# Pooling mixer, matrix LSTM and squared-ReLU MLPs over 1024 tokens

A Trainium2 kernel in raw Bass, and a series of changes to it. Each change is traced through the code, then its result is given.

The kernel runs two residual blocks over two halves of 512 tokens: a windowed pooling mixer and an eight-head matrix LSTM, each followed by a squared-ReLU MLP. The sync engine streams weight blocks into two `raw` slots, the scalar and vector engines split each block into `w_hi` and `w_lo`, and the tensor engine forms every weight product in three passes into four PSUM banks. `group_done` counts finished groups, and `evac_s` counts the reads by the scalar or vector engine that free a bank. GPSIMD runs the residual and norm chains 1 to 6 in the background, while the first and the last chain run on the vector engine with the scalar engine moving the data. Semaphores order the engines, and several buffers are views of others: `relu` is `kw` and `prob`, `band_consts` lies in `cols`, and `x_tok` reads `y`.

## The inputs

The reference program's inputs, by name, type and shape:

~~~text
x: float32 [1, 1024, 1024]
mix_pre_g: float32 [2, 1024]
mix_post_g: float32 [2, 1024]
ffn_pre_g: float32 [2, 1024]
ffn_post_g: float32 [2, 1024]
pool_w: float32 [1, 4, 256, 256]
pool_b: float32 [1, 1024]
pool_scale: float32 [1, 1024]
mlstm_w_in: float32 [1, 1024, 4112]
mlstm_conv_w: float32 [1, 4, 2048]
mlstm_conv_b: float32 [1, 2048]
mlstm_i_bias: float32 [1, 8]
mlstm_f_bias: float32 [1, 8]
mlstm_head_norm_w: float32 [1, 1024]
mlstm_w_out: float32 [1, 1024, 1024]
mlp_w1: float32 [2, 1024, 4096]
mlp_w2: float32 [2, 4096, 1024]
~~~

## The kernel

This version passes the check below. Parts that the changes do not touch are left out, as marked.

~~~python
from contextlib import ExitStack
import numpy as np
import concourse.bass as bass
from concourse import mybir
ALU = mybir.AluOpType
ACT = mybir.ActivationFunctionType
F32 = mybir.dt.float32
F32R = mybir.dt.float32r
RADD = bass.bass_isa.ReduceOp.add
P = 128
D = 1024
SEQ = 1024
HALVES = 2
T = SEQ // HALVES
KT = D // P
D_FF = 4 * D
HEADS = 8
HEAD_DIM = D // HEADS
TAPS = 4
LC = 128
CPH = T // LC
WINDOWS = (2, 4, 8, 16)
GROUP = D // len(WINDOWS)
HALO = 16
EPS = 1e-6
KSCALE = HEAD_DIM ** -0.5
NEG = -1e30
BLK = 8 * P
FT = 4
W1_BLOCKS = FT
W2_BLOCKS = KT // 2
CHUNK_BLOCKS = W1_BLOCKS + W2_BLOCKS
CHUNKS = D_FF // (FT * P)
POOL_BLOCKS = 2
HEAD_BLOCKS = 4
GATE_ROW_F = 32
D_POOL = 0
D_MLP = (POOL_BLOCKS, POOL_BLOCKS + CHUNKS * CHUNK_BLOCKS + 1 + HEADS * HEAD_BLOCKS + 2 * W2_BLOCKS)
D_GATE = D_MLP[0] + CHUNKS * CHUNK_BLOCKS
D_HEAD = D_GATE + 1
D_OUT = D_HEAD + HEADS * HEAD_BLOCKS
DRAM_BLOCKS = D_MLP[1] + CHUNKS * CHUNK_BLOCKS
RAW = 2
SPLIT = 2
BANKS = 4
STEPS = HALVES * HEADS
V_MIX_PRE, V_MIX_POST, V_FFN_PRE, V_FFN_POST = 0, 16, 32, 48
V_POOL_B, V_POOL_S = 64, 72
V_CONV_W, V_CONV_B = 80, 144
V_HEAD_NORM, V_GATE_B = 160, 168
VECS = 169
C_IDENT, C_MASK = 0, P
CONSTS = P + T
NW = len(WINDOWS)
B_SELF, B_NEXT, B_FIRST = 0, NW * P, NW * (P + HALO)
BANDS = NW * (P + 2 * HALO)
MLP_INTERLUDES = {
# ... lines 58 to 62 left out
LSTM_NORM_STEPS = (2, 5, 11, 14)
SECOND_POOL = ("W3 W4 W5 W6 W7 G0 G1 G2 G3 S0 S1 S2 S3 S4 S5 G4 G5 S6 S7 G6 G7").split()
# ... lines 65 to 73 left out
def heads_out(j):
    return j // FT - 1 if j > FT and j % FT == 1 else None
def plan():
# ... lines 77 to 85 left out
    def block_ends():
        p["block_end"].append(len(p["evac"]))
    def pool():
        for b in range(POOL_BLOCKS):
            block(("pool", b), D_POOL + b)
# ... lines 91 to 95 left out
    def mlp(layer, half):
        for c in range(CHUNKS):
            for f in range(W1_BLOCKS):
                block(("w1", layer, half, c, f), D_MLP[layer] + c * CHUNK_BLOCKS + f)
                group(("w1", layer, half, c, f), "act")
                block_ends()
            for b in range(W2_BLOCKS):
                block(("w2", layer, half, c, b), D_MLP[layer] + c * CHUNK_BLOCKS + W1_BLOCKS + b)
                for d in range(2):
                    group(("w2", layer, half, c, 2 * b + d), "dve")
                block_ends()
# ... lines 107 to 130 left out
class OwnSteps:
    def __init__(self, engine, sem):
        self.engine, self.sem, self.n, self.loop = engine, sem, 0, 0
    def begin(self, ins):
        self.n += 1
        ins.then_inc(self.sem, 1)
        return self.n
    def end(self, n):
        self.engine.wait_ge(self.sem, n + self.loop)
    def finish(self, ins):
        self.end(self.begin(ins))
    def repeat(self, i, per):
        self.loop = i * per
        self.start, self.per = self.n, per
    def repeated(self, times):
        assert self.n - self.start == self.per, (self.n - self.start, self.per)
        self.n, self.loop = self.start + self.per * times, 0
def build(nc, x_in, x_tokens, weights, vecs_in, consts_in, bands_in, out):
    plan_ = plan()
    BLOCK, DRAM, GROUPS, EVAC, BLOCK_END = (
        plan_["block"], plan_["dram"], plan_["group"], plan_["evac"], plan_["block_end"])
    NB = len(DRAM)
    with ExitStack() as ctx:
        def sb(name, shape, dt=F32):
            return ctx.enter_context(nc.sbuf_tensor(name, shape, dt))
        def psum(name, shape):
            return ctx.enter_context(nc.psum_tensor(name, shape, F32))
        def sem(name):
            return ctx.enter_context(nc.semaphore(name))
# ... lines 160 to 195 left out
        state = sb("state", [P, HEADS, HEAD_DIM + 1])
        mid = sb("mid", [P, CPH - 1, HEAD_DIM + 1])
        rows = sb("rows", [P, T])
        cols = sb("cols", [P, 2, CPH, P])
        small = sb("small", [P, 8, CPH])
        zrow = sb("zrow", [HEADS, LC])
        m_run = sb("m_run", [HEADS, STEPS])
        relu = [kw, prob]
        parts = [inter_b[:, 0, :], inter_b[:, 1, :]]
        squares = [qs[:, :], vT[:, :], kT[:, :], oT[:, 0, :], oT[:, 1, :], hnorm[:, :],
                   craw[:, 0, 0:T], craw[:, 1, 0:T]]
        token_sq = mx_b[:, :, :].rearrange("p a t -> p (a t)")
        x_halo = qT[:, :, :].rearrange("p a t -> p (a t)")
        ssq = sb("ssq", [P, 2, HALVES * CPH])
        rs = sb("rs", [P, HALVES * CPH])
        band_consts = cols[:, :, :, :].rearrange("p h c r -> p (h c r)")[:, 0:BANDS]
        self_band = [kw[:, :], prob[:, :], sq[:, :], acc[:, :]]
        next_band = [win[:, i // CPH, (i % CPH) * NW * HALO:(i % CPH + 1) * NW * HALO] for i in range(HALVES * CPH)]
        def x_tok(half, c):
            if half == 1 and c < 0:
                return x_halo
            return y[half][:, 2 * c:2 * c + 2, :].rearrange("p a t -> p (a t)")
        bank = [psum(f"bank{i}", [P, T]) for i in range(BANKS)]
        core = [psum(f"core{i}", [P, T]) for i in range(4)]
        x_scratch = nc.dram_tensor("x_scratch", [HALVES, KT, P, T], F32).ap()
        row_scratch = nc.dram_tensor("row_scratch", [HALVES, 2, HEADS, T], F32).ap()
# ... lines 222 to 241 left out
        evac_s = {"dve": sem("evac_dve"), "act": sem("evac_act")}
        hid_ready = sem("hidden_ready")
        hn_ready = sem("hn_ready")
        pooled_ready = sem("pooled_ready")
        acc_ready = sem("acc_ready")
        tot_ready = sem("total_ready")
        std_ready = sem("std_ready")
        rstd_ready = sem("rstd_ready")
        xold_landed = {w: [sem(f"xold_landed_{w}{i}") for i in range(2)] for w in ("act", "pool")}
        xold_used = sem("xold_used")
        xnew_ready = sem("xnew_ready")
        stored = {w: sem(f"x_stored_{w}") for w in ("act", "pool")}
        out_stored = {w: sem(f"out_stored_{w}") for w in ("act", "pool")}
        dve_own = sem("dve_own")
        act_own = sem("act_own")
        pool_own = sem("pool_own")
        craw_ready = sem("craw_ready")
        conv_ready = sem("conv_ready")
        qk_ready = sem("qk_ready")
        gate_z = sem("gate_z")
        gate_l = sem("gate_l")
        gate_args = sem("gate_args")
        gate_exp = sem("gate_exp")
        gate_rows = sem("gate_rows")
        gate_cols = sem("gate_cols")
        gate_cols_ready = sem("gate_cols_ready")
        rows_stored = sem("rows_stored")
        bcast_landed = [sem(f"bcast_landed{i}") for i in range(2)]
        mm_ready = sem("masked_max_ready")
# ... lines 271 to 287 left out
        CHAINS = [
# ... lines 289 to 297 left out
        CHAIN = {key: n for n, (key, *_) in enumerate(CHAINS)}
        LAST_GROUP = {
# ... lines 300 to 304 left out
        NORM_POST = (0, 2, 4, 6, 8, 10, 12, 13)
        NORM_PRE = (1, 3, 5, 7, 9, 11)
        NORMS = 14
        FOREGROUND = (0, 1, 13)
        BACKGROUND = 2
        EVACS = {"act": W1_BLOCKS, "dve": KT}
        def evacuated(eng, key, add=0):
            who, count = EVAC[GROUPS[key]]
            eng.wait_ge(evac_s[who], count + add)
        def hid_tile(layer, half, c):
            per = CHUNKS * FT
            if layer == "lstm":
                return 2 * per + FT * c
            return (2 * per + STEPS if layer else 0) + half * per + FT * c
        @block.sync
        def _(sp):
# ... lines 321 to 328 left out
            def mlp(layer, half):
                for a, b, what in segments(layer, half):
                    n0 = BLOCK["w1", layer, half, a, 0]
                    if b - a > 1:
                        with sp.Fori(0, b - a) as i:
                            for k in range(CHUNK_BLOCKS):
                                at = i * CHUNK_BLOCKS + (DRAM[n0] + k)
                                load(n0 + k, weights[bass.ds(at, 1), :, :].rearrange("o p f -> (o p) f"),
                                     i * CHUNK_BLOCKS)
                    else:
                        loads(n0, n0 + CHUNK_BLOCKS)
            loads(0, POOL_BLOCKS)
            mlp(0, 0)
            mlp(0, 1)
            loads(BLOCK["gate", 0], BLOCK["w1", 1, 0, 0, 0])
            mlp(1, 0)
            mlp(1, 1)
        @block.tensor
        def _(pe):
            def split_ready(n, add=0):
                pe.wait_ge(hi_ready, n + 1 + add)
                pe.wait_ge(lo_ready, n + 1 + add)
            def bank_free(g, i=0):
                if g >= BANKS:
                    who, count = EVAC[g - BANKS]
                    pe.wait_ge(evac_s[who], count + i * EVACS[who])
            def sum_squares(n, tiles=range(KT)):
                for k in tiles:
                    at = KT * FOREGROUND.index(n) + k
                    pe.wait_ge(sq_ready, at + 1)
                    nc.tensor.matmul(core[3][:, :], ones[:, :], squares[k],
                                     start=(k == 0), stop=(k == KT - 1)).then_inc(sq_summed, 1)
            def three_passes(g, slot, cols_of, hi, lo, tiles, before=None):
                n, o = len(tiles), bank[g % BANKS][:, :]
                for k, t in enumerate(tiles):
                    if before:
                        before(k)
                    c = cols_of(k)
                    a, b = w_hi[:, slot, c:c + P], w_lo[:, slot, c:c + P]
                    nc.tensor.matmul(o, a, hi[:, t, :], start=(k == 0), stop=False)
                    nc.tensor.matmul(o, a, lo[:, t, :], start=False, stop=False)
                    last = nc.tensor.matmul(o, b, hi[:, t, :], start=False, stop=(k == n - 1))
                last.then_inc(group_done, 1)
            def window_tile(half, k):
                w, at = k // 2, KT * half + k
                o = core[at % 3]
                if at >= 3:
                    pe.wait_ge(pooled_ready, at - 2)
                for c in range(CPH):
                    i = half * CPH + c
                    pe.wait_ge(bands_ready, i + 1)
                    f = slice(k * P, (k + 1) * P)
                    last = nc.tensor.matmul(o[:, c * LC:(c + 1) * LC], x_tok(half, c)[:, f],
                                            self_band[c][:, w * P:(w + 1) * P],
                                            start=True, stop=(i == 0))
                    if i:
                        last = nc.tensor.matmul(o[:, c * LC:c * LC + HALO], x_tok(half, c - 1)[:, f],
                                                next_band[i - 1][:, w * HALO:(w + 1) * HALO],
                                                start=False, stop=True)
                last.then_inc(windows_done, 1)
# ... lines 389 to 420 left out
            def mlp(layer, half):
                first_of_all = (layer, half) == (0, 0)
                if not first_of_all:
                    pe.wait_ge(hn_ready, CHAIN["pool" if layer == 0 else "lstm", half] + 1)
                for a, b, what in segments(layer, half):
                    def chunk(i):
                        n0 = BLOCK["w1", layer, half, a, 0]
                        g0 = GROUPS["w1", layer, half, a, 0]
                        for f in range(W1_BLOCKS):
                            split_ready(n0 + f, i * CHUNK_BLOCKS)
                            bank_free(g0 + f, i)
                            follow = first_of_all and a == 0 and f == 0
                            three_passes(g0 + f, (n0 + f) % SPLIT, lambda k: k * P,
                                         hn_hi[half], hn_lo[half], range(KT),
                                         (lambda k: pe.wait_ge(hn0_tiles, k + 1)) if follow else None)
                        second_product(n0 + W1_BLOCKS, g0 + W1_BLOCKS, hid_tile(layer, half, a), i)
                    if b - a > 1:
                        with pe.Fori(0, b - a) as i:
                            chunk(i)
                    else:
                        chunk(0)
# ... lines 442 to 469 left out
            W = HEAD_DIM + 1
# ... lines 471 to 477 left out
            def numerators(j):
                pe.wait_ge(prob_ready, j + 1)
                pe.wait_ge(qs_ready, j + 1)
                pe.wait_ge(gate_cols_ready, j // HEADS + 1)
                for c in range(CPH):
                    s = slice(c * LC, (c + 1) * LC)
# ... lines 484 to 497 left out
            def lstm():
                pe.wait_ge(vecs_in_s, 32)
                for j in range(STEPS + 1):
                    half = j // HEADS
                    g = heads_out(j)
                    if g is not None:
                        second_product(BLOCK["out", g, 0], GROUPS["out", g, 0], hid_tile("lstm", 0, g))
                    if j < STEPS and j % HEADS == 0:
                        pe.wait_ge(hn_ready, CHAIN["mlp0", half] + 1)
                        project(("gate", half), BLOCK["gate", half], half)
                    for t, work in enumerate((turn, updates, numerators, turn_back)):
                        if j < STEPS:
                            project(("head", j, t), BLOCK["head", j, t], half)
                        if t == 0 and j % HEADS == 1:
                            turn_gates(half)
                        if j:
                            work(j - 1)
                g = STEPS // FT - 1
                second_product(BLOCK["out", g, 0], GROUPS["out", g, 0], hid_tile("lstm", 0, g))
            for k in range(KT):
                window_tile(0, k)
            for d in range(KT):
                pool_group(0, d)
            pe.wait_ge(x_halo_s, 16)
            for k in range(3):
                window_tile(1, k)
            pe.wait_ge(consts_set, 2)
            sum_squares(0)
            for step in SECOND_POOL:
                k = int(step[1])
                if step[0] == "W":
                    window_tile(1, k)
                elif step[0] == "G":
                    pool_group(1, k)
                else:
                    sum_squares(1, [k])
            mlp(0, 0)
            mlp(0, 1)
# ... lines 536 to 538 left out
            sum_squares(NORMS - 1)
        def normed(eng, steps, outs, src, gain):
            g = vecs[:, gain:gain + 1]
            if eng is not nc.gpsimd:
# ... lines 543 to 560 left out
        def by(chain):
            if chain in (0, len(CHAINS) - 1):
                return "act", int(chain > 0)
            return "pool", chain - 1
        def xold_load(eng, chain, k):
            (_, half), _, _, source = CHAINS[chain]
            at = KT * chain + k
            if at >= 2:
                eng.wait_ge(xold_used, at - 1)
            src = x_in[half, k] if source == "input" else x_scratch[half, k]
            eng.dma_start(xold[:, at % 2, :], src).then_inc(xold_landed[by(chain)[0]][at % 2], 16)
        def xnew_store(eng, chain, k):
            (_, half), _, pre, _ = CHAINS[chain]
            eng.wait_ge(xnew_ready, KT * chain + k + 1)
            if pre is None:
                eng.dma_start(out[half, k], y[half][:, k, :]).then_inc(out_stored[by(chain)[0]], 16)
            else:
                eng.dma_start(x_scratch[half, k], y[half][:, k, :]).then_inc(stored[by(chain)[0]], 16)
        def add_residual(eng, steps, chain, dma, beside=None):
            (_, half), post, _, _ = CHAINS[chain]
            eng.wait_ge(rstd_ready, NORM_POST[chain] + 1)
            if dma:
                xold_load(eng, chain, 0)
            for k in range(KT):
                if dma and k + 1 < KT:
                    xold_load(eng, chain, k + 1)
                at = KT * chain + k
                scaled = steps.begin(normed(eng, steps, [step_t[:, :]], y[half][:, k, :], post + k))
                if beside:
                    beside(k)
                steps.end(scaled)
                who, before = by(chain)
                eng.wait_ge(xold_landed[who][at % 2], 16 * (before * KT // 2 + k // 2 + 1))
                eng.tensor_tensor(y[half][:, k, :], xold[:, at % 2, :], step_t[:, :], ALU.add).then_inc(xnew_ready, 1)
                eng.wait_ge(xnew_ready, at + 1)
                eng.sem_inc(xold_used, 1)
                if dma:
                    xnew_store(eng, chain, k)
        def norm_parts(eng, steps, half, gain, n):
            eng.wait_ge(rstd_ready, n + 1)
            for k in range(KT):
                steps.finish(normed(eng, steps, [step_t[:, :], hn_hi[half][:, k, :]], y[half][:, k, :], gain + k))
                steps.finish(eng.tensor_tensor(hn_lo[half][:, k, :], step_t[:, :],
                                               hn_hi[half][:, k, :].bitcast(F32), ALU.subtract))
        def chain_work(eng, steps, chain, dma):
            (_, half), _, pre, _ = CHAINS[chain]
            add_residual(eng, steps, chain, dma)
            if pre is not None:
                sum_of_squares(eng, steps, y[half], NORM_PRE[chain])
        def chain_end(eng, steps, chain):
            (_, half), _, pre, _ = CHAINS[chain]
            norm_parts(eng, steps, half, pre, NORM_PRE[chain])
            who, before = by(chain)
            eng.wait_ge(stored[who], 16 * KT * (before + 1))
            eng.sem_inc(hn_ready, 1)
        @block.gpsimd
        def _(pool):
            steps = OwnSteps(pool, pool_own)
            def total(n):
                pool.wait_ge(acc_ready, n - BACKGROUND + 1)
                pool.wait_ge(rstd_ready, n)
                nc.gpsimd.partition_all_reduce(tot[:, :], acc[:, :], P, RADD).then_inc(tot_ready, 1)
            def background(chain):
                key, _, pre, _ = CHAINS[chain]
                half = key[1]
                evacuated(pool, LAST_GROUP[key])
                sum_of_squares(pool, steps, y[half], NORM_POST[chain])
                total(NORM_POST[chain])
                chain_work(pool, steps, chain, True)
                if pre is not None:
                    total(NORM_PRE[chain])
                    chain_end(pool, steps, chain)
            pool.memset(eps[:, :], EPS).then_inc(consts_set, 1)
            pool.memset(ones[:, :], 1.0).then_inc(consts_set, 1)
            pool.wait_ge(vecs_in_s, 32)
            for chain in range(1, len(CHAINS) - 1):
                background(chain)
            pool.wait_ge(out_stored["pool"], 16 * KT)
        @block.scalar
        def _(act):
            steps = OwnSteps(act, act_own)
            def split_hi(n, add=0, landed=0):
                if n >= NB:
                    return
                act.wait_ge(raw_landed[n % RAW], 16 * (n // RAW + 1) + landed)
                if n >= SPLIT:
                    act.wait_ge(group_done, BLOCK_END[n - SPLIT] + add)
                nc.scalar.copy(w_hi[:, n % SPLIT, :], raw[:, n % RAW, :]).then_inc(hi_ready, 1)
            def root(n):
                src = tot
                if n in FOREGROUND:
                    act.wait_ge(sq_summed, KT * (FOREGROUND.index(n) + 1))
                    src = core[3]
                    if n:
                        act.wait_ge(rstd_ready, n)
                else:
                    act.wait_ge(tot_ready, n - BACKGROUND + 1)
                nc.scalar.activation(tot[:, :], src[:, :], ACT.Sqrt, bias=eps[:, :], scale=1.0 / D).then_inc(std_ready, 1)
            def mlp(layer, half):
                for a, b, what in segments(layer, half):
                    n0 = BLOCK["w1", layer, half, a, 0]
                    g0 = GROUPS["w1", layer, half, a, 0]
                    t0 = hid_tile(layer, half, a)
                    def chunk(i):
                        for k in range(CHUNK_BLOCKS):
                            split_hi(n0 + k + 1, i * 12, i * (16 * CHUNK_BLOCKS // RAW))
                            if k >= W1_BLOCKS:
                                continue
                            act.wait_ge(group_done, g0 + k + 1 + i * 12)
                            if t0 + k >= 2:
                                act.wait_ge(hid_ready, t0 + k - 1 + i * FT)
                            r = relu[k % 2][:, :]
                            nc.scalar.activation(r, bank[(g0 + k) % BANKS][:, :], ACT.Relu).then_inc(evac_s["act"], 1)
                            act.wait_ge(evac_s["act"], EVAC[g0 + k][1] + i * EVACS["act"])
                            nc.scalar.activation(hid_hi[:, k, :], r, ACT.Square).then_inc(hidhi_ready, 1)
                    if b - a > 1:
                        with act.Fori(0, b - a) as i:
                            chunk(i)
                    else:
                        chunk(0)
                    if what == "norm":
                        root(norms.pop(0))
            def gates(half):
                t = [y[half][0:HEADS, i, :] for i in range(8)]
                act.wait_ge(gate_z, half + 1)
                steps.finish(nc.scalar.activation(t[2], t[1], ACT.Abs))
                steps.finish(nc.scalar.activation(t[3], t[2], ACT.Exp, scale=-1.0))
                nc.scalar.activation(t[4], t[3], ACT.Ln, bias=1.0).then_inc(gate_l, 1)
            def gate_weights(half):
# ... lines 690 to 696 left out
                act.wait_ge(gate_exp, half + 1)
                act.dma_start(row_scratch[half, 0], t[3]).then_inc(rows_stored, 16)
                act.dma_start(row_scratch[half, 1], rows[64:64 + HEADS, :]).then_inc(rows_stored, 16)
            def lstm():
                for j in range(STEPS + 1):
                    half = j // HEADS
                    g = heads_out(j)
                    if j in LSTM_NORM_STEPS:
                        root(norms.pop(0))
                    if g is not None:
                        for b in range(W2_BLOCKS):
                            split_hi(BLOCK["out", g, b] + 1)
                    if j % HEADS == 1:
                        act.wait_ge(rows_stored, 32 * (half + 1))
                        rows_to_all(j - 1)
                    if j == STEPS:
                        decay_matrix(j - 1)
                        by_tokens(j - 1)
                        head_norm(j - 1)
                        continue
                    if j % HEADS == 0:
                        split_hi(BLOCK["gate", half] + 1)
                    split_hi(BLOCK["head", j, 0] + 1)
                    conv_input(j, 0)
                    if j:
                        decay_matrix(j - 1)
                        by_tokens(j - 1)
                    split_hi(BLOCK["head", j, 1] + 1)
                    if j % HEADS == 0:
                        gates(half)
                    act.wait_ge(conv_ready, 2 * j + 1)
                    if j >= 2:
                        act.wait_ge(qs_ready, j - 1)
                        act.wait_ge(turned, j - 1)
                    nc.scalar.activation(qT[:, j % 2, :], win[:, 0, HALO:], ACT.Silu).then_inc(qk_ready, 1)
                    if j % HEADS:
                        rows_to_all(j)
                    conv_input(j, 1)
                    split_hi(BLOCK["head", j, 2] + 1)
                    act.wait_ge(conv_ready, 2 * j + 2)
                    nc.scalar.activation(kT[:, :], win[:, 1, HALO:], ACT.Silu).then_inc(qk_ready, 1)
                    act.wait_ge(group_done, GROUPS["head", j, 2] + 1)
                    nc.scalar.copy(vT[:, :], bank[GROUPS["head", j, 2] % BANKS][:, :]).then_inc(evac_s["act"], 1)
                    split_hi(BLOCK["head", j, 3] + 1)
                    if j:
                        head_squares(j - 1)
                        head_root(j - 1)
                    act.wait_ge(group_done, GROUPS["head", j, 3] + 1)
                    if j >= 2:
                        act.wait_ge(gated_ready, j - 1)
# ... lines 747 to 753 left out
            def conv_input(j, t):
                act.wait_ge(group_done, GROUPS["head", j, t] + 1)
                if j:
                    act.wait_ge(conv_ready, 2 * j - 1 + t)
                nc.scalar.copy(craw[:, t, HALO:], bank[GROUPS["head", j, t] % BANKS][:, :]).then_inc(evac_s["act"], 1)
            def rows_to_all(j):
                if j >= 2:
                    act.wait_ge(prob_ready, j - 1)
                    act.wait_ge(state_ready, j - 1)
                    act.wait_ge(qs_ready, j - 1)
                for r, dst in enumerate((mx_b, inter_b)):
                    act.dma_start(dst[:, j % 2, :],
                                  row_scratch[j // HEADS, r, j % HEADS:j % HEADS + 1, :].to_broadcast([P, T])
                                  ).then_inc(bcast_landed[j % 2], 16)
            def decay_matrix(j):
                h, head = j // HEADS, j % HEADS
                act.wait_ge(mm_ready, j + 1)
                act.wait_ge(gate_cols_ready, h + 1)
                for c in range(CPH):
                    s = slice(c * LC, (c + 1) * LC)
                    last = nc.scalar.activation(mx_b[:, j % 2, s], mx_b[:, j % 2, s], ACT.Exp,
                                                bias=cols[:, h, c, head:head + 1])
                last.then_inc(decays, 1)
            def by_tokens(j):
                h, head = j // HEADS, j % HEADS
                act.wait_ge(turned, j + 1)
                if j:
                    act.wait_ge(num_done, j)
                for c in range(CPH):
                    s = slice(c * LC, (c + 1) * LC)
                    last = nc.scalar.activation(kw[:, s], core[0][:, s], ACT.Copy,
                                                scale=cols[:, h, c, 32 + head:33 + head])
                last.then_inc(kw_ready, 1)
                nc.scalar.copy(v_tok[:, :, 0:HEAD_DIM],
                               core[1][:, :].rearrange("p (c d) -> p c d", c=CPH)).then_inc(vtok_ready, 1)
            def head_squares(j):
                act.wait_ge(num_done, j + 1)
# ... lines 791 to 805 left out
            def square(n, k):
                i = FOREGROUND.index(n)
                half = 1 if n == NORMS - 1 else 0
                if i:
                    act.wait_ge(sq_summed, KT * (i - 1) + k + 1)
                nc.scalar.activation(squares[k], y[half][:, k, :], ACT.Square).then_inc(sq_ready, 1)
            def token_roots(half):
# ... lines 813 to 816 left out
                s = slice(half * CPH, (half + 1) * CPH)
                act.wait_ge(consts_set, 1)
                nc.scalar.activation(ssq[:, 1, s], ssq[:, 0, s], ACT.Sqrt, bias=eps[:, :],
                                     scale=1.0 / D).then_inc(tok_std, 1)
            def pooled_high(half, k):
                at = KT * half + k
                act.wait_ge(windows_done, at + 1)
                nc.scalar.activation(hn_hi[half][:, k, :], core[at % 3][:, :], ACT.Copy,
                                     scale=vecs[:, V_MIX_PRE + k:V_MIX_PRE + k + 1]).then_inc(pooled_hi, 1)
            def pool_out(half, k):
                g = GROUPS["pool", half, k]
                act.wait_ge(group_done, g + 1)
                nc.scalar.activation(y[half][:, k, :], bank[g % BANKS][:, :], ACT.Identity,
                                     bias=pool_bs[:, k:k + 1],
                                     scale=vecs[:, V_POOL_S + k:V_POOL_S + k + 1]).then_inc(evac_s["act"], 1)
# ... lines 832 to 846 left out
            token_roots(1)
            act.wait_ge(bs_ready, 1)
            for k in range(KT):
                pool_out(0, k)
                act.wait_ge(evac_s["act"], EVAC[GROUPS["pool", 0, k]][1])
                square(0, k)
            for k in range(2):
                xold_load(act, 0, k)
            root(norms.pop(0))
            for k in range(KT):
                pooled_high(1, k)
                xnew_store(act, 0, k)
                square(1, k)
                if k + 2 < KT:
                    xold_load(act, 0, k + 2)
                if k >= 6:
                    for d in range(2):
                        pool_out(1, 2 * (k - 6) + d)
            split_hi(POOL_BLOCKS)
            root(norms.pop(0))
            for d in range(4, KT):
                pool_out(1, d)
            for k in range(KT):
                act.wait_ge(hn0_part, k + 1)
                nc.scalar.copy(hn_hi[0][:, k, :], parts[k % 2]).then_inc(hn0_hi, 1)
            mlp(0, 0)
            mlp(0, 1)
            lstm()
            mlp(1, 0)
            mlp(1, 1)
            last = len(CHAINS) - 1
            for k in range(KT):
                evacuated(act, ("w2", 1, 1, CHUNKS - 1, k))
                square(NORMS - 1, k)
            for k in range(2):
                xold_load(act, last, k)
            root(norms.pop(0))
            for k in range(KT):
                xnew_store(act, last, k)
                if k + 2 < KT:
                    xold_load(act, last, k + 2)
            act.wait_ge(out_stored["act"], 16 * KT)
        @block.vector
        def _(dve):
            steps = OwnSteps(dve, dve_own)
            norms = list(range(NORMS))
            def split_lo(n, add_b=0, add_g=0):
                if n >= NB:
                    return
                dve.wait_ge(hi_ready, n + 1 + add_b)
                dve.tensor_tensor(w_lo[:, n % SPLIT, :], raw[:, n % RAW, :],
                                  w_hi[:, n % SPLIT, :].bitcast(F32), ALU.subtract).then_inc(lo_ready, 1)
# ... lines 899 to 920 left out
            def pooled_low(half, k):
                at = KT * half + k
                dve.wait_ge(pooled_hi, at + 1)
                dve.scalar_tensor_tensor(out=hn_lo[half][:, k, :], in0=core[at % 3][:, :],
                                         scalar=vecs[:, V_MIX_PRE + k:V_MIX_PRE + k + 1],
                                         in1=hn_hi[half][:, k, :].bitcast(F32),
                                         op0=ALU.mult, op1=ALU.subtract).then_inc(pooled_ready, 1)
            def take_out(half, n0, g0, first, add_b=0, add_g=0):
                for b in range(W2_BLOCKS):
                    split_lo(n0 + b + 1, add_b)
                    for d in range(2):
# ... lines 932 to 934 left out
                        if first:
                            dve.tensor_copy(y[half][:, k, :], bank[g % BANKS][:, :]).then_inc(evac_s["dve"], 1)
                        else:
                            dve.tensor_tensor(y[half][:, k, :], bank[g % BANKS][:, :], y[half][:, k, :],
                                              ALU.add).then_inc(evac_s["dve"], 1)
            def mlp(layer, half):
                for a, b, what in segments(layer, half):
                    n0 = BLOCK["w1", layer, half, a, 0]
                    g0 = GROUPS["w1", layer, half, a, 0]
                    t0 = hid_tile(layer, half, a)
                    m0 = (2 * layer + half) * CHUNKS * FT + a * FT
                    def chunk(i):
                        for f in range(W1_BLOCKS):
                            split_lo(n0 + f + 1, i * CHUNK_BLOCKS)
                            dve.wait_ge(evac_s["act"], EVAC[g0 + f][1] + i * EVACS["act"])
                            r = relu[f % 2][:, :]
                            if t0 + f:
                                dve.wait_ge(hid_ready, t0 + f + i * FT)
                            steps.finish(dve.tensor_tensor(relu_sq[:, :], r, r, ALU.mult))
                            dve.wait_ge(hidhi_ready, m0 + f + 1 + i * FT)
                            dve.tensor_tensor(hid_lo[:, f, :], relu_sq[:, :], hid_hi[:, f, :].bitcast(F32),
                                              ALU.subtract).then_inc(hid_ready, 1)
                        take_out(half, n0 + W1_BLOCKS, g0 + W1_BLOCKS, a == 0, i * CHUNK_BLOCKS, i * 12)
                    if b - a > 1:
                        with dve.Fori(0, b - a) as i:
                            steps.repeat(i, W1_BLOCKS)
                            chunk(i)
                        steps.repeated(b - a)
                    else:
                        chunk(0)
                    if what == "norm":
                        reciprocal_root(norms.pop(0))
            def gates(half):
                t = [y[half][0:HEADS, i, :] for i in range(8)]
                g = GROUPS["gate", half]
                dve.wait_ge(group_done, g + 1)
                o = bank[g % BANKS]
                bi = V_GATE_B
                fr = GATE_ROW_F
                dve.tensor_scalar(t[1], o[fr:fr + HEADS, :], vecs[fr:fr + HEADS, bi:bi + 1], None,
                                  ALU.add).then_inc(gate_z, 1)
                steps.finish(dve.tensor_scalar(t[0], o[0:HEADS, :], vecs[0:HEADS, bi:bi + 1], None, ALU.add))
                dve.wait_ge(gate_z, half + 1)
                dve.sem_inc(evac_s["dve"], 1)
            def gate_chain(half):
# ... lines 980 to 997 left out
                steps.finish(ins)
                dve.tensor_tensor(t[7], t[2], t[3], ALU.add).then_inc(gate_args, 1)
            def gate_tail(half):
                t = [y[half][0:HEADS, i, :] for i in range(8)]
# ... lines 1002 to 1005 left out
            def gate_columns(half):
                dve.wait_ge(gate_cols, half + 1)
                dve.tensor_copy(cols[:, half, :, :].rearrange("p c r -> p (c r)"), core[3][:, :]).then_inc(gate_cols_ready, 1)
            def conv(j, t):
                tile = t * HEADS + j % HEADS
                src = craw[:, t, :]
                dve.wait_ge(evac_s["act"], EVAC[GROUPS["head", j, t]][1])
                steps.finish(dve.tensor_copy(src[:, 0:HALO], taps[:, tile, :]))
                dve.tensor_copy(taps[:, tile, :], src[:, T:T + HALO])
                if j:
                    dve.wait_ge(qk_ready, 2 * j - 1 + t)
                dst = win[:, t, HALO:]
                for i in range(TAPS):
                    lag = TAPS - 1 - i
                    w = vecs[:, V_CONV_W + i * 2 * HEADS + tile:V_CONV_W + i * 2 * HEADS + tile + 1]
                    view = src[:, HALO - lag:HALO + T - lag]
                    if i == 0:
                        steps.finish(dve.tensor_scalar(dst, view, w, vecs[:, V_CONV_B + tile:V_CONV_B + tile + 1],
                                                       ALU.mult, ALU.add))
                    elif i < TAPS - 1:
                        steps.finish(dve.scalar_tensor_tensor(out=dst, in0=view, scalar=w, in1=dst,
                                                              op0=ALU.mult, op1=ALU.add))
                    else:
                        dve.scalar_tensor_tensor(out=dst, in0=view, scalar=w, in1=dst,
                                                 op0=ALU.mult, op1=ALU.add).then_inc(conv_ready, 1)
            def probabilities(j):
                dve.wait_ge(turned, j + 1)
                dve.wait_ge(decays, j + 1)
                if j:
                    dve.wait_ge(num_done, j)
                dve.scalar_tensor_tensor(out=prob[:, :], in0=core[2][:, :], scalar=KSCALE, in1=mx_b[:, j % 2, :],
                                         op0=ALU.mult, op1=ALU.mult).then_inc(prob_ready, 1)
# ... lines 1038 to 1075 left out
            def gate_head(j):
                k = j % HEADS
                dve.wait_ge(hT_done, j + 1)
                dve.wait_ge(evac_s["act"], EVAC[GROUPS["head", j, 3]][1])
                steps.finish(dve.scalar_tensor_tensor(out=relu_sq[:, :], in0=core[0][:, :],
                                                      scalar=vecs[:, V_HEAD_NORM + k:V_HEAD_NORM + k + 1],
# ... lines 1082 to 1084 left out
                dve.tensor_tensor(hid_lo[:, j % FT, :], relu_sq[:, :], hid_hi[:, j % FT, :].bitcast(F32),
                                  ALU.subtract).then_inc(hid_ready, 1)
            def rows_for(j):
                dve.wait_ge(bcast_landed[j % 2], 32 * (j // 2 + 1))
                dve.tensor_tensor(mx_b[:, j % 2, :], mask, mx_b[:, j % 2, :], ALU.subtract).then_inc(mm_ready, 1)
                dve.wait_ge(qk_ready, 2 * j + 1)
                if j:
                    dve.wait_ge(num_done, j)
                dve.tensor_tensor(qs[:, :], qT[:, j % 2, :], inter_b[:, j % 2, :], ALU.mult).then_inc(qs_ready, 1)
            def lstm():
                steps.finish(dve.memset(taps[:, :, :], 0.0))
                for j in range(STEPS + 1):
# ... lines 1097 to 1100 left out
                    if g is not None:
                        take_out(g // 2, BLOCK["out", g, 0], GROUPS["out", g, 0], g % 2 == 0)
                    if j == STEPS:
                        probabilities(j - 1)
                        states(j - 1)
                        normalize(j - 1, lambda: None)
                        gate_head(j - 1)
                        continue
                    if j % HEADS == 0:
                        split_lo(BLOCK["gate", half] + 1)
                        gates(half)
                    split_lo(BLOCK["head", j, 0] + 1)
                    if j % HEADS == 1:
                        rows_for(j - 1)
                    conv(j, 0)
                    if j % HEADS == 1:
                        gate_columns(half)
                    if j:
                        probabilities(j - 1)
                    split_lo(BLOCK["head", j, 1] + 1)
                    if j % HEADS == 0:
                        gate_chain(half)
                    if j:
                        states(j - 1)
                    conv(j, 1)
                    split_lo(BLOCK["head", j, 2] + 1)
                    if j % HEADS:
                        rows_for(j)
                    if j:
                        normalize(j - 1, lambda: split_lo(BLOCK["head", j, 3] + 1))
                        gate_head(j - 1)
                    else:
                        split_lo(BLOCK["head", j, 3] + 1)
                    if j % HEADS == 0:
                        gate_tail(half)
                g = STEPS // FT - 1
                take_out(g // 2, BLOCK["out", g, 0], GROUPS["out", g, 0], g % 2 == 0)
            dve.memset(state[:, :, :], 0.0)
            dve.memset(rows[:, :], 0.0)
# ... lines 1140 to 1165 left out
            who, before = by(0)
            dve.wait_ge(stored[who], 16 * KT)
            dve.sem_inc(hn_ready, 1)
            mlp(0, 0)
# ... lines 1170 to 1176 left out
def kernel(x, mix_pre_g, mix_post_g, ffn_pre_g, ffn_post_g, pool_w, pool_b, pool_scale,
# ... lines 1178 to 1226 left out
    args = [nc.dram_tensor(name, a.shape, F32, kind="ExternalInput").ap() for name, a in arrays.items()]
    out = nc.dram_tensor("out_tiles", x_tiles.shape, F32, kind="ExternalOutput").ap()
# ... lines 1229 to 1232 left out
~~~

## The check

Each version is built for the chip and then run in the instruction-level simulator with its race detector on. The run must end, and the outputs must be finite and agree with the reference within bounds. A version can fail by a data race (a PSUM bank conflict among them), a semaphore race, a deadlock, NaN or inf, wrong values, a read of memory that it has not written, or a refusal by the build. The simulator fills memory that was never written with NaN and refuses most reads of bytes that still belong to an earlier tile.

## Change 1, to the kernel above

~~~diff
--- before.py
+++ after.py
@@ -202,6 +202,7 @@
         m_run = sb("m_run", [HEADS, STEPS])
         relu = [kw, prob]
         parts = [inter_b[:, 0, :], inter_b[:, 1, :]]
+        ones_row = relu_sq
         squares = [qs[:, :], vT[:, :], kT[:, :], oT[:, 0, :], oT[:, 1, :], hnorm[:, :],
                    craw[:, 0, 0:T], craw[:, 1, 0:T]]
         token_sq = mx_b[:, :, :].rearrange("p a t -> p (a t)")
@@ -255,7 +256,6 @@
         dve_own = sem("dve_own")
         act_own = sem("act_own")
         pool_own = sem("pool_own")
-        craw_ready = sem("craw_ready")
         conv_ready = sem("conv_ready")
         qk_ready = sem("qk_ready")
         gate_z = sem("gate_z")
@@ -352,6 +352,9 @@
                 if g >= BANKS:
                     who, count = EVAC[g - BANKS]
                     pe.wait_ge(evac_s[who], count + i * EVACS[who])
+            def keep_clock(o, times):
+                for _ in range(times):
+                    nc.tensor.matmul(o[:, :], ones[:, :], ones_row[:, :], start=True, stop=True)
             def sum_squares(n, tiles=range(KT)):
                 for k in tiles:
                     at = KT * FOREGROUND.index(n) + k
@@ -514,6 +517,8 @@
                             work(j - 1)
                 g = STEPS // FT - 1
                 second_product(BLOCK["out", g, 0], GROUPS["out", g, 0], hid_tile("lstm", 0, g))
+            pe.wait_ge(consts_set, 3)
+            keep_clock(core[3], 12)
             for k in range(KT):
                 window_tile(0, k)
             for d in range(KT):
@@ -521,8 +526,9 @@
             pe.wait_ge(x_halo_s, 16)
             for k in range(3):
                 window_tile(1, k)
-            pe.wait_ge(consts_set, 2)
             sum_squares(0)
+            evacuated(pe, ("pool", 0, KT - 1))
+            keep_clock(bank[3], 9)
             for step in SECOND_POOL:
                 k = int(step[1])
                 if step[0] == "W":
@@ -632,6 +638,7 @@
                     chain_end(pool, steps, chain)
             pool.memset(eps[:, :], EPS).then_inc(consts_set, 1)
             pool.memset(ones[:, :], 1.0).then_inc(consts_set, 1)
+            pool.memset(ones_row[:, :], 1.0).then_inc(consts_set, 1)
             pool.wait_ge(vecs_in_s, 32)
             for chain in range(1, len(CHAINS) - 1):
                 background(chain)
@@ -776,6 +783,7 @@
                 last.then_inc(decays, 1)
             def by_tokens(j):
                 h, head = j // HEADS, j % HEADS
+                act.wait_ge(gate_cols_ready, h + 1)
                 act.wait_ge(turned, j + 1)
                 if j:
                     act.wait_ge(num_done, j)
@@ -1110,11 +1118,10 @@
                         split_lo(BLOCK["gate", half] + 1)
                         gates(half)
                     split_lo(BLOCK["head", j, 0] + 1)
-                    if j % HEADS == 1:
-                        rows_for(j - 1)
                     conv(j, 0)
                     if j % HEADS == 1:
                         gate_columns(half)
+                        rows_for(j - 1)
                     if j:
                         probabilities(j - 1)
                     split_lo(BLOCK["head", j, 1] + 1)
@@ -1122,8 +1129,11 @@
                         gate_chain(half)
                     if j:
                         states(j - 1)
+                    if j % HEADS == 0:
+                        split_lo(BLOCK["head", j, 2] + 1)
                     conv(j, 1)
-                    split_lo(BLOCK["head", j, 2] + 1)
+                    if j % HEADS:
+                        split_lo(BLOCK["head", j, 2] + 1)
                     if j % HEADS:
                         rows_for(j)
                     if j:
~~~

The change adds `keep_clock` matmuls over `ones_row`, an alias of `relu_sq`, drops `craw_ready`, adds a wait in `by_tokens`, and reorders `rows_for` and one `split_lo`. Two things are to be checked: whether `core[3]`, `bank[3]` and `relu_sq` hold no live data while `keep_clock` uses them, and whether the vector engine's new order in `lstm` leaves no circular wait with `decay_matrix` and `split_hi`.

`window_tile` writes `core[at % 3]`, and `sum_squares(0)` later opens `core[3]` with `start=(k == 0)`, so the first twelve matmuls overwrite nothing live. `consts_set` of 3 covers the memsets of `ones` and `ones_row`. Group 7 uses bank 7 % 4 = 3; `evacuated` waits for its read by `pool_out(0, 7)`, and group 11 is the bank's next. The vector engine writes `relu_sq` in `mlp` only after `evac_s["act"]` of a w1 group, whose matmuls follow `keep_clock` in program order.

At step 1 the vector engine runs `conv(1, 0)`, `gate_columns`, `rows_for(0)`. The scalar engine issues `rows_to_all(0)`, the split and `conv_input(1, 0)` before `decay_matrix(0)` asks for `mm_ready` of 1, so all that these need from it is already given.

At steps 0 and 8 the earlier `split_lo` needs the `split_hi` behind `conv_input(j, 1)`. The scalar engine reaches that with `conv_ready` of 2j + 1, raised by `conv(j, 0)` earlier on the vector engine. It asks for 2j + 2 only afterwards, so no circle forms.

Verdict: it passes the check.

Result: the version passed the check.

## Change 2, on top of change 1

~~~diff
--- before.py
+++ after.py
@@ -526,9 +526,8 @@
             pe.wait_ge(x_halo_s, 16)
             for k in range(3):
                 window_tile(1, k)
+            pe.wait_ge(consts_set, 2)
             sum_squares(0)
-            evacuated(pe, ("pool", 0, KT - 1))
-            keep_clock(bank[3], 9)
             for step in SECOND_POOL:
                 k = int(step[1])
                 if step[0] == "W":
@@ -713,9 +712,6 @@
                     if g is not None:
                         for b in range(W2_BLOCKS):
                             split_hi(BLOCK["out", g, b] + 1)
-                    if j % HEADS == 1:
-                        act.wait_ge(rows_stored, 32 * (half + 1))
-                        rows_to_all(j - 1)
                     if j == STEPS:
                         decay_matrix(j - 1)
                         by_tokens(j - 1)
@@ -724,10 +720,14 @@
                     if j % HEADS == 0:
                         split_hi(BLOCK["gate", half] + 1)
                     split_hi(BLOCK["head", j, 0] + 1)
+                    if j % HEADS == 1:
+                        act.wait_ge(rows_stored, 32 * (half + 1))
+                        rows_to_all(j - 1)
                     conv_input(j, 0)
                     if j:
-                        decay_matrix(j - 1)
-                        by_tokens(j - 1)
+                        work = (by_tokens, decay_matrix) if j % HEADS == 1 else (decay_matrix, by_tokens)
+                        for f in work:
+                            f(j - 1)
                     split_hi(BLOCK["head", j, 1] + 1)
                     if j % HEADS == 0:
                         gates(half)
~~~

The change removes the `keep_clock` on `bank[3]`, issues `rows_to_all(j - 1)` after a `split_hi`, and runs `by_tokens` before `decay_matrix` at each half's second step. Two things are to be checked: whether `by_tokens` reads `cols` and `core[0]` only after they are written, and whether the later `rows_to_all` leaves no circular wait among `bcast_landed`, `mm_ready` and `conv_ready`.

At step 1 `by_tokens(0)` starts with `act.wait_ge(gate_cols_ready, h + 1)`, a wait for 1, and then waits for `turned` of 1. The copy in `gate_columns` raises the first, and `turned` covers `core[0]`. At step 9 the counts are 2 and 9, with `num_done` of 8 as well. `gate_columns` follows `conv(j, 0)` on the vector engine, and that needs `conv_input(j, 0)` and a `split_hi`, both issued ahead of `by_tokens`. The reads of `cols` and `core[0]` are therefore ordered, and the wait needs no later scalar work.

`split_hi` waits for `raw_landed` and `group_done`, neither of which depends on the broadcast that now follows it. `rows_to_all(8)` asks for counts of 7, which head 6 supplied. Its two DMAs add 32, so `bcast_landed[0]` reaches 32 for head 0 and 160 for head 8, the fifth head in that slot.

`rows_for(j - 1)` then raises `mm_ready` for `decay_matrix`, and `conv_ready` of 2j + 1 comes from `conv(j, 0)`, before `rows_for`. The chain runs one way. The tensor engine's restored `consts_set` wait for 2 is already met, since it waited for 3.

Verdict: it passes the check.

Result: the version passed the check.

## Change 3, on top of change 2

~~~diff
--- before.py
+++ after.py
@@ -249,6 +249,7 @@
         std_ready = sem("std_ready")
         rstd_ready = sem("rstd_ready")
         xold_landed = {w: [sem(f"xold_landed_{w}{i}") for i in range(2)] for w in ("act", "pool")}
+        x_last_landed = sem("last_old_x_landed")
         xold_used = sem("xold_used")
         xnew_ready = sem("xnew_ready")
         stored = {w: sem(f"x_stored_{w}") for w in ("act", "pool")}
@@ -526,8 +527,9 @@
             pe.wait_ge(x_halo_s, 16)
             for k in range(3):
                 window_tile(1, k)
-            pe.wait_ge(consts_set, 2)
             sum_squares(0)
+            evacuated(pe, ("pool", 0, KT - 1))
+            keep_clock(bank[3], 9)
             for step in SECOND_POOL:
                 k = int(step[1])
                 if step[0] == "W":
@@ -590,13 +592,18 @@
                 if dma and k + 1 < KT:
                     xold_load(eng, chain, k + 1)
                 at = KT * chain + k
+                last = chain == len(CHAINS) - 1
+                old = y[0][:, k, :] if last else xold[:, at % 2, :]
                 scaled = steps.begin(normed(eng, steps, [step_t[:, :]], y[half][:, k, :], post + k))
                 if beside:
                     beside(k)
                 steps.end(scaled)
                 who, before = by(chain)
-                eng.wait_ge(xold_landed[who][at % 2], 16 * (before * KT // 2 + k // 2 + 1))
-                eng.tensor_tensor(y[half][:, k, :], xold[:, at % 2, :], step_t[:, :], ALU.add).then_inc(xnew_ready, 1)
+                if last:
+                    eng.wait_ge(x_last_landed, 16)
+                else:
+                    eng.wait_ge(xold_landed[who][at % 2], 16 * (before * KT // 2 + k // 2 + 1))
+                eng.tensor_tensor(y[half][:, k, :], old, step_t[:, :], ALU.add).then_inc(xnew_ready, 1)
                 eng.wait_ge(xnew_ready, at + 1)
                 eng.sem_inc(xold_used, 1)
                 if dma:
@@ -883,16 +890,14 @@
             mlp(1, 0)
             mlp(1, 1)
             last = len(CHAINS) - 1
+            act.wait_ge(out_stored["pool"], 16 * KT)
+            act.dma_start(y[0][:, :, :], x_scratch[1].rearrange("k p t -> p k t")).then_inc(x_last_landed, 16)
             for k in range(KT):
                 evacuated(act, ("w2", 1, 1, CHUNKS - 1, k))
                 square(NORMS - 1, k)
-            for k in range(2):
-                xold_load(act, last, k)
             root(norms.pop(0))
             for k in range(KT):
                 xnew_store(act, last, k)
-                if k + 2 < KT:
-                    xold_load(act, last, k + 2)
             act.wait_ge(out_stored["act"], 16 * KT)
         @block.vector
         def _(dve):
~~~

The change loads the last chain's old x into `y[0]` with one DMA signalled by `x_last_landed`, and restores `keep_clock` on `bank[3]`. Two things are to be checked: whether all earlier accesses of `y[0]` and stores to `x_scratch[1]` are complete when that DMA is issued, and whether `out_stored["pool"]` can reach its count without scalar work placed after the wait.

Chain 6 is half 0's last and runs on GPSIMD. `NORM_PRE` has six entries, for chains 0 to 5, so chain 6 has no `pre` and its eight stores go from `y[0]` to `out`, adding 16 × 8 = 128 to `out_stored["pool"]`. Each store waits for its `xnew_ready`. The new scalar wait for `16 * KT` therefore covers the chain's reads and writes of `y[0]`. Before chain 6, `chain_end` of chain 5 waited for `stored["pool"]` of 16 × 8 × 5 = 640, so the stores to `x_scratch[1]` have landed too. The vector engine reads the old x in `y[0]` only after `x_last_landed` of 16.

Chain 6 loads its own `xold` tiles and needs `rstd_ready` of 13, so the root of norm 12. The final `root(norms.pop(0))` is norm 13, whose squares come just before it; norm 12 was popped earlier, ahead of the wait. 128 is reached without later scalar work.

For `keep_clock`, `sum_squares(0)` has waited for `sq_ready` of 8, and `square(0, 7)` follows the evacuation of `bank[3]`.

Verdict: it passes the check.

Result: the version passed the check.

## Change 4, on top of change 2

~~~diff
--- before.py
+++ after.py
@@ -526,8 +526,9 @@
             pe.wait_ge(x_halo_s, 16)
             for k in range(3):
                 window_tile(1, k)
-            pe.wait_ge(consts_set, 2)
             sum_squares(0)
+            evacuated(pe, ("pool", 0, KT - 1))
+            keep_clock(bank[3], 9)
             for step in SECOND_POOL:
                 k = int(step[1])
                 if step[0] == "W":
@@ -783,7 +784,6 @@
                 last.then_inc(decays, 1)
             def by_tokens(j):
                 h, head = j // HEADS, j % HEADS
-                act.wait_ge(gate_cols_ready, h + 1)
                 act.wait_ge(turned, j + 1)
                 if j:
                     act.wait_ge(num_done, j)
~~~

The change restores the nine `keep_clock` matmuls on `bank[3]` and removes the `gate_cols_ready` wait from `by_tokens`. Two things are to be checked: whether `bank[3]` is evacuated before `keep_clock` writes it, and whether at every step another wait orders the read of `cols` in `by_tokens` after the copy in `gate_columns`.

`pool_out(0, 7)` reads `bank[7 % BANKS]`, which is `bank[3]`, and raises `evac_s["act"]` to 8. `evacuated` waits for 8, and the bank's next group is number 11, `pool_group(1, 3)`. `keep_clock(bank[3], 9)` touches nothing unread.

On most steps `work` puts `decay_matrix` first, and its `act.wait_ge(gate_cols_ready, h + 1)` stands ahead of `by_tokens` in the scalar engine's queue. At steps 1 and 9 `by_tokens` goes first. For `by_tokens(0)` the waits left are `turned` of 1, and no `num_done`, because j is 0. On the tensor engine `turn_gates` precedes `turn`, so `turned` tells that the gate columns lie in `core[3]`. It tells nothing of the vector engine's copy from `core[3]` into `cols`.

That copy waits for `gate_cols` alone. The scale operand `cols[:, h, c, 32 + head:33 + head]` is thus read with no order against the write in `gate_columns(0)`. A read that goes first also takes bytes that are not the gates, since `band_consts` is a view of `cols`. The pair is a race on `cols`, at step 1.

Verdict: it fails with a data race.

Result: the version failed with a data race.

~~~text
RaceCondition: Single-core race (core 0)
WRITE(cols) without proper synchronization with prior op READ(cols) which is Activation instruction #383, but this WRITE is only synchronized with Activation instructions through #382.
Prior Instruction I-9519 : ACT Activation wait:S[core_turned]>=1 out=[dt.float32@kw_set:[[512, 128], [1, 128]]] in=[dt.float32@core0_set:[[512, 128], [1, 128]], 0, dt.float32@cols_set+32:[[1024, 128], [1, 1]], 0] func=ActivationFunctionType.Copy 
Current Instruction I-11810 : DVE TensorCopy wait:S[gate_cols]>=1 out=[dt.float32@cols_set:[[1024, 128], [1, 512]]] in=[dt.float32@core3_set:[[512, 128], [1, 512]]]  update:S[gate_cols_ready]++1
~~~
